# A change to a kernel

A Trainium2 kernel in raw Bass. Each change is traced through the code before it is run; then its result is given, and at the end why.

## The inputs

From the reference program:

~~~python
D_MODEL = 2048
BATCH = 1
SEQ = 256
DEPTH = 1
CHUNK = 64
N_MIXERS = 2
N_RWKV = (DEPTH + N_MIXERS - 1) // N_MIXERS
N_MAMBA = DEPTH // N_MIXERS
RWKV_HEAD = 64
RWKV_HEADS = D_MODEL // RWKV_HEAD
LORA_DECAY = 96
LORA_ICLR = 96
LORA_VALUE = 64
LORA_GATE = 256
GN_EPS = 64e-5
SSM_INNER = 2 * D_MODEL
SSM_HEAD = 64
SSM_HEADS = SSM_INNER // SSM_HEAD
SSM_GROUPS = 8
SSM_HPG = SSM_HEADS // SSM_GROUPS
SSM_STATE = 128
SSM_CONV = 4
SSM_BC = SSM_GROUPS * SSM_STATE
SSM_CONV_DIM = SSM_INNER + 2 * SSM_BC
SSM_PROJ = SSM_INNER + SSM_CONV_DIM + SSM_HEADS
FFN_HIDDEN = 5504
FFN_CONV = 3
RMS_EPS = 1e-6
N_MOD = 6
ATTN_WIDTH = D_MODEL // 2
HEAD_DIM = 64
N_Q_HEADS = ATTN_WIDTH // HEAD_DIM
N_KV_HEADS = 2
GROUP = N_Q_HEADS // N_KV_HEADS
KV_WIDTH = N_KV_HEADS * HEAD_DIM
WINDOW = 128
BLOCK = 128
RNN_WIDTH = D_MODEL - ATTN_WIDTH
RNN_HEAD_DIM = 128
N_RNN_HEADS = RNN_WIDTH // RNN_HEAD_DIM
MIX_WIDTH = ATTN_WIDTH + RNN_WIDTH
D_FF = 4 * D_MODEL
EPS = 1e-6
def setup_inputs(seed=0):
    out = dict(first_inputs(seed))
    for name, value in second_inputs(seed + 1).items():
        if name != "x":
            out[name + "_2"] = value
    return out
def setup_inputs(seed=0):
    import zlib
    import numpy as np
    out = dict(_drawn_inputs(seed))
    spreads = {}
    factors = {'rwkv_w1': 3.418,
     'rwkv_w2': 3.391,
     'rwkv_a0': 2.79,
     'rwkv_ln_b': 8.0,
     'ffn_conv_b': 8.0,
     'rnn_lb_logits_2': 8.0,
     'rnn_norm_gain_2': 2.827,
     'attn_sinks_2': 2.728,
     'attn_out_gain_2': 3.177}
    for name, (base, spread) in spreads.items():
        noise = np.random.default_rng([zlib.crc32(name.encode()), seed]).standard_normal(out[name].shape)
        drawn = base * np.exp(spread * noise) if base else spread * noise
        out[name] = jnp.asarray(drawn.astype(out[name].dtype))
    for name, factor in factors.items():
        out[name] = (out[name] * factor).astype(out[name].dtype)
    return out
~~~

## The kernel

This version passes the check below. Parts that the changes do not touch are left out, as marked.

~~~python
from contextlib import ExitStack
import numpy as np
import concourse.bass as bass
from concourse import mybir
ALU = mybir.AluOpType
ACT = mybir.ActivationFunctionType
AX = mybir.AxisListType.X
F32 = mybir.dt.float32
FR = mybir.dt.float32r
U32 = mybir.dt.uint32
P = 128
T = 256
# ... lines 13 to 34 left out
    at, out = 0, {}
# ... lines 36 to 45 left out
class Steps:
    def __init__(self, sem, names):
        self.sem, self.n = sem, len(names)
        self.place = {name: i + 1 for i, name in enumerate(names)}
    def __call__(self, b, name):
        return self.sem, b * self.n + self.place[name]
def weave(*streams):
    streams = [x for x in streams if x is not None]
    while streams:
        for x in list(streams):
            if next(x, "end") == "end":
                streams.remove(x)
# ... lines 58 to 66 left out
def two_blocks(nc, A):
    ctx = ExitStack()
    with ctx:
        def sem(name):
            return ctx.enter_context(nc.semaphore("s_" + name))
        def sb(stack, name, shape, dt=F32):
            return stack.enter_context(nc.sbuf_tensor(name, shape, dt))
# ... lines 74 to 130 left out
        end_r = len(stream)
# ... lines 132 to 135 left out
        end_f = len(stream)
        stream += flat(g_p)
        end_p = len(stream)
# ... lines 139 to 141 left out
        end_m = len(stream)
# ... lines 143 to 149 left out
        s_sc, s_bt, s_ga, s_gb = sem("sc"), sem("bt"), sem("ga"), sem("gb")
        s_sq, s_sqmm, s_ms, s_rt, s_rst = sem("sq"), sem("sqmm"), sem("ms"), sem("rt"), sem("rst")
# ... lines 152 to 154 left out
        s_rm, s_xn, s_pm, s_pg = sem("rm"), sem("xn"), sem("pm"), sem("pg")
        s_utz, s_ut, s_cv, s_cv1, s_cv2, s_sl, s_gv = (
            sem("utz"), sem("ut"), sem("cv"), sem("cv1"), sem("cv2"), sem("sl"), sem("gv"))
        s_fh, s_fl = sem("fh"), sem("fl")
        s_y0, s_y1, s_y2 = sem("y0"), sem("y1"), sem("y2")
        s_m64, s_lw0, s_lw1, s_z0 = sem("m64"), sem("lw0"), sem("lw1"), sem("z0")
        s_bi, s_kdd, s_kz, s_kd, s_vtp, s_vt, s_mk, s_am0 = (
# ... lines 162 to 176 stand in the diff
        gA = Steps(sem("gA"), "lb f q g ln it0 it1 it2 it3 p0 p1 L0_0 L0_1 p2 p3 p4 p5 p6 p7".split()
                   + "sq0 sq1 sq2 rt0 sq3 rt1 rt2 rt3".split())
        gV = Steps(sem("gV"), "lb0 lb2 lb3 lbr lb4 lb5 ff ky cs fc d0 d1 d2 d3 s0 p0 s1 p1".split()
                   + [x for n in range(1, 8) for x in ([f"s{n + 1}", f"p{n + 1}"] if n < 7 else [])
                      + [f"L{n}_{g}" for g in range(4)]]
                   + "rs0 rs1 rs2 rc0 om0 rs3 rc1 om1 rc2 om2 rc3 om3".split())
        hP = [Steps(sem(f"hP{k}"), "sc0 tr0 av0 sc1 tr1 av1".split()) for k in range(3)]
        hA = [Steps(sem(f"hA{k}"), "ex0 pr0 pt0 ex1 pr1 pt1 at".split()) for k in range(3)]
        hV = [Steps(sem(f"hV{k}"), "ss0 mx0 nm0 dn0 rc0 ss1 mx1 nm1 dn1 rc1".split()) for k in range(3)]
# ... lines 186 to 198 left out
        BT = sb(ctx, "BT", [P, 96])
        SC = sb(ctx, "SC", [P, 16])
        GA = sb(ctx, "GA", [P, 16])
        GB = sb(ctx, "GB", [P, 16])
        OMKA = sb(ctx, "OMKA", [P, 16])
        STA = sb(ctx, "STA", [P, T])
        RST = sb(ctx, "RST", [P, T])
# ... lines 206 to 212 stand in the diff
            if tag in "ab":
                ACC[tag] = sb(stack, f"ACC{tag}", [P, 2, 1024])
        def weight_rings(stack, tag):
# ... lines 216 to 221 left out
        SG = sb(st_a, "SG", [P, 2, T])
# ... lines 223 to 235 left out
        st_s = ExitStack()
        W2 = sb(st_s, "W2", [96, 256])
        A2 = sb(st_s, "A2", [96, 256])
        G2 = sb(st_s, "G2", [P, 2, 256])
# ... lines 240 to 258 stand in the diff
        Y1, Y2 = (z[:, 0:2, :].rearrange("p i t -> p (i t)") for z in (MX, XX))
        Y1i, Y2i = (z.rearrange("p (i t) -> p i t", i=2) for z in (Y1, Y2))
        st_b = ExitStack()
# ... lines 262 to 306 left out
        ident, ones, blk = cst("ident"), cst("ones"), cst("blk")
        lmask, istack, gmask = cst("lmask"), cst("istack"), cst("gmask")
        cwo, cbo = VOFF["ffn_conv_w"][0], VOFF["ffn_conv_b"][0]
        def b2(x):
            return x[:, :].rearrange("p (i t) -> p i t", i=2)
        def b4(x):
            return x[:, :].rearrange("p (m n) -> p m n", m=4)
        def b8(x):
            return x[:, :].rearrange("p (g t) -> p g t", g=8)
# ... lines 316 to 339 left out
        def barrier(e, tally, counted=True):
            if counted:
                e.drain().then_inc(s_bar, 1)
            e.wait_ge(s_bar, 4 * tally.up("bar"))
# ... lines 344 to 382 left out
        A_READ = {"z": (aA, "s1"), "a": (aA, "a1"), "n": (aV, "max"), "bt0": (aA, "bkt0"), "bt1": (aA, "bkt1"),
                  "g0": (aV, "gm0"), "g1": (aV, "gm1"), "g2": (aV, "gm2"), "g3": (aV, "gm3"), "bb": (aV, "bo"),
                  "bv": (aA, "uv1")}
        def a_bank(b, name):
            return banks[6 + (11 * b + A_USES.index(name)) % 2]
        def a_before(b, name):
            u = 11 * b + A_USES.index(name) - 2
            if u < 0:
# ... lines 391 to 397 stand in the diff
        def g_bank(name):
            return banks[6 + G_USES.index(name) % 2]
        def g_read(name):
# ... lines 401 to 404 left out
        head_streams = [((0, 3, 6), 0), ((1, 4, 7), 2), ((2, 5), 4)]
        at_done = {}
        for k, (tiles, base) in enumerate(head_streams):
# ... lines 408 to 414 stand in the diff
        for (a, a_end), (f1, f2) in zip(thirds, g_f):
# ... lines 416 to 422 stand in the diff
        for i, item in enumerate(stream):
            seen[i % RAWN] += 16 * len(item["parts"])
            landed.append((s_raw[i % RAWN], seen[i % RAWN]))
        def sync_program(sp):
            for i, item in enumerate(stream):
                slot = i % RAWN
                for tag, lo, hi, bar in ring_of:
# ... lines 430 to 442 left out
        def tensor_program(pe):
            tally = Tally()
# ... lines 445 to 472 left out
            def gemm(gm, acts, ready, limit):
                for g, chunks in enumerate(gm.groups):
                    nt = n_tiles(gm, g)
                    for ch in chunks:
# ... lines 477 to 480 left out
                        for kk_, k in enumerate(ch["ks"]):
                            if g == 0:
                                pe.wait_ge(*ready(k))
                            for t in range(nt):
# ... lines 485 to 488 left out
                                bank = banks[i % 7]
# ... lines 490 to 497 left out
            def stage_a(b):
                s, j0 = sets[b % 3], 2 * b
                AR, BKT, BO = s["AR"], s["BKT"], s["BO"]
                def take(name):
                    before = a_before(b, name)
                    if before:
                        pe.wait_ge(*before)
                    return a_bank(b, name)
                pe.wait_ge(s_lw0, 32 * b + 32)
                bank = take("z")
# ... lines 508 to 511 left out
                bank = take("a")
# ... lines 513 to 515 left out
                mm.then_inc(aP.sem, 1)
                yield
                yield
                pe.wait_ge(*aA(b, "sq"))
                pe.matmul(take("n")[:, :], blk, kp[:, :], start=True, stop=True).then_inc(aP.sem, 1)
# ... lines 521 to 526 left out
                pe.wait_ge(*aV(b, "bk"))
                for gg in range(2):
                    bank = take(f"bt{gg}")
                    for m in range(4):
# ... lines 531 to 545 stand in the diff
                bank = take("bv")
                for g in range(4):
                    mm = pe.transpose(bank[:, g * P:(g + 1) * P],
                                      HV[:, j0 + g // 2, 1 + P * (g % 2):1 + P * (g % 2) + P], ident)
                mm.then_inc(aP.sem, 1)
# ... lines 551 to 625 stand in the diff
                    if c < 3:
# ... lines 627 to 660 stand in the diff
                yield
            def heads(k):
# ... lines 663 to 692 left out
            def hgrn():
                def take(name):
                    before = g_before(name)
                    if before:
                        pe.wait_ge(*before)
                    return g_bank(name)
# ... lines 699 to 701 left out
                for g4 in range(4):
                    bank = take(f"it{g4}")
# ... lines 704 to 711 left out
                for g4 in range(4):
                    bank = take(f"d{g4}")
# ... lines 714 to 722 left out
                for li, h in levels:
# ... lines 724 to 727 left out
                    if li == 0:
                        ev = DE[:, 0, :].rearrange("p (b t) -> p b t", t=2 * h)
                        for g4 in range(2):
                            bank = take(f"L0_{g4}")
# ... lines 732 to 737 left out
                    else:
                        part = DE[:, li % 2, :].rearrange("p (g t) -> p g t", t=P)
                        for g4 in range(4):
                            bank = take(f"L{li}_{g4}")
# ... lines 742 to 783 left out
            barrier(pe, tally)
            walk(0)
# ... lines 786 to 792 stand in the diff
                weave(stage_t(r), stage_s(r - 1) if r else None, stage_a(r + 1) if r < 7 else None)
            weave(stage_s(7))
            barrier(pe, tally)
# ... lines 796 to 805 left out
            barrier(pe, tally)
            rms("p", ND)
            gemm(g_p, xc, lambda k: (s_xl, split_at["p"] + k + 1), g_p.end)
            barrier(pe, tally)
# ... lines 810 to 827 left out
        def scalar_program(act):
            tally = Tally()
# ... lines 830 to 891 left out
            def stage_a(b):
                s, j0 = sets[b % 3], 2 * b
                BKT, UV = s["BKT"], s["UV"]
# ... lines 895 to 901 left out
                act.wait_ge(*aP(b, "a"))
# ... lines 903 to 905 left out
                a.then_inc(aA.sem, 1)
                yield
                act.wait_ge(*aV(b, "kk"))
                act.activation(kp[:, :], kk[:, :], ACT.Square).then_inc(aA.sem, 1)
                yield
                act.wait_ge(*aV(b, "cum"))
                act.activation(pp[:, :], cum[:, :], ACT.Exp, scale=-KAPPA).then_inc(aA.sem, 1)
                yield
                act.wait_ge(*aG(b, "pm"))
                act.activation(pm[:, :], pm[:, :], ACT.Exp, scale=-KAPPA).then_inc(aA.sem, 1)
                act.activation(cum[:, :], cum[:, :], ACT.Exp, scale=KAPPA).then_inc(aA.sem, 1)
                act.wait_ge(*aV(b, "max"))
                act.activation(kp[:, :], kp[:, :], ACT.Sqrt).then_inc(aA.sem, 1)
                yield
                yield
# ... lines 921 to 931 stand in the diff
                for gg in range(2):
# ... lines 933 to 968 stand in the diff
                for c in range(4):
                    u0 = 64 if c % 2 == 0 else 0
# ... lines 971 to 984 stand in the diff
                yield
                act.wait_ge(*sV(b, "var"))
                act.activation(Y2, Y2, ACT.Sqrt).then_inc(sA.sem, 1)
                yield
                act.wait_ge(*sV(b, "nrm"))
                for i in range(2):
                    a = act.activation(Y1i[:, i, :], Y1i[:, i, :], ACT.Identity, scale=vec("rwkv_ln_w", j0 + i, 1),
                                       bias=vec("rwkv_ln_b", j0 + i, 1))
                a.then_inc(sA.sem, 1)
                yield
                yield
# ... lines 996 to 1096 left out
            barrier(act, tally)
# ... lines 1098 to 1100 left out
                    walk(j // 5)
                xa_hi("r", j)
            gemm(g_r, g_v.end, evac_to(to_r), mix_hook("k"))
# ... lines 1104 to 1113 stand in the diff
            for j in range(ND):
                act.activation(XB[:, j, 0:T], R[:, j, :], ACT.Copy).then_inc(s_xh, 1)
            gemm(g_o, lim, evac_to(to_r))
            rms("o", [R[:, j, :] for j in range(ND)], lambda j: (s_ev, g_o.tile_end))
# ... lines 1118 to 1206 left out
        def vector_program(dve):
            tally = Tally()
# ... lines 1209 to 1335 left out
            def split_all(stage, dst):
                for j in range(ND):
                    dve.wait_ge(s_xh, split_at[stage] + j + 1)
                    dve.tensor_tensor(dst(j)[:, T:2 * T], R[:, j, :], dst(j)[:, 0:T].bitcast(F32),
                                      ALU.subtract).then_inc(s_xl, 1)
            def stage_a(b):
                s, j0 = sets[b % 3], 2 * b
                AR, GM, BO, DM, DC = s["AR"], s["GM"], s["BO"], s["DM"], s["DC"]
                yield
                if b:
                    dve.wait_ge(*aV(b - 1, "bo"))
                for i in range(2):
                    d = dve.tensor_scalar(b2(kk)[:, i, :], K[:, j0 + i, :], vec("rwkv_k_k", j0 + i, 1), None,
                                          ALU.mult)
                d.then_inc(aV.sem, 1)
                dve.wait_ge(*aA(b, "s1"))
                dve.tensor_tensor_scan(cum[:, :], M64[:, :], sig[:, :], 0.0, ALU.mult, ALU.add).then_inc(aV.sem, 1)
                yield
                yield
                dve.wait_ge(*aP(b, "n"))
                dve.tensor_scalar(kp[:, :], a_bank(b, "n")[:, :], 1e-24, None, ALU.max).then_inc(aV.sem, 1)
                yield
                ends = b8(pp)[:, :, 63:64]
                dve.wait_ge(*aA(b, "pp"))
                dve.tensor_tensor(DM[:, :, :], ends.to_broadcast([P, 8, 2]),
                                  blk[:, None, 0:128:64].to_broadcast([P, 8, 2]), ALU.mult)
                dve.tensor_copy(DC[:, :, None], ends)
                if b > 2:
                    dve.wait_ge(*sP(b - 3, "y3"))
                dve.tensor_tensor(AR[:, :, 64:128], R[:, j0:j0 + 2, :].rearrange("p i (c t) -> p (i c) t", c=4),
                                  b8(pp), ALU.mult).then_inc(aV.sem, 1)
                yield
                dve.wait_ge(*aA(b, "rt"))
                dve.reciprocal(kp[:, :], kp[:, :]).then_inc(aV.sem, 1)
                dve.wait_ge(*aV(b, "rec"))
                dve.tensor_tensor(kk[:, :], kk[:, :], kp[:, :], ALU.mult).then_inc(aV.sem, 1)
                yield
                dve.wait_ge(*aA(b, "a1"))
                dve.wait_ge(*aV(b, "kkn"))
                for i in range(2):
                    d = dve.tensor_scalar(b2(kp)[:, i, :], b2(a_)[:, i, :], vec("rwkv_k_a", j0 + i, 1),
                                          OMKA[:, j0 + i:j0 + i + 1], ALU.mult, ALU.add)
                d.then_inc(aV.sem, 1)
                dve.wait_ge(*aA(b, "pm"))
                dve.scalar_tensor_tensor(out=AR[:, :, 0:64], in0=b8(kk), scalar=-1.0, in1=b8(pm), op0=ALU.mult,
                                         op1=ALU.mult).then_inc(aV.sem, 1)
                yield
# ... lines 1383 to 1390 stand in the diff
                yield
                for i in range(2):
                    d = dve.scalar_tensor_tensor(out=b2(BO)[:, i, :], in0=R[:, j0 + i, :],
                                                 scalar=vec("rwkv_r_k", j0 + i, 1), in1=b2(kp)[:, i, :],
# ... lines 1395 to 1434 stand in the diff
                    u1 = u0 + 64
# ... lines 1436 to 1448 stand in the diff
                            dve.tensor_tensor(STT[:, :, :], sv, ST[:, :, :], ALU.add).then_inc(sV.sem, 1)
                        else:
                            dve.tensor_copy(STT[:, :, :], sv).then_inc(sV.sem, 1)
                        dve.wait_ge(*sP(b, f"y{c}"))
                        dve.wait_ge(*sV(b, f"stt{c}"))
# ... lines 1454 to 1467 stand in the diff
                dve.wait_ge(*sV(b, "rec"))
                dve.tensor_tensor(Y1, Y1, Y2, ALU.mult).then_inc(sV.sem, 1)
                yield
# ... lines 1471 to 1477 stand in the diff
                bank = banks[2 * k]
                for n, tile in enumerate(tiles):
                    for hp in range(2):
# ... lines 1481 to 1488 left out
                        dve.scalar_tensor_tensor(out=SS[:, s, 128:384], in0=bank[:, 128:384], scalar=0.125,
                                                 in1=BI[:, hq, :], op0=ALU.mult,
                                                 op1=ALU.add).then_inc(hV[k].sem, 1)
# ... lines 1492 to 1626 left out
            barrier(dve, tally)
# ... lines 1628 to 1633 left out
                if j:
                    xa_lo("r", j - 1)
            gemm(g_r, g_v.end, evac_to(to_r), mix_hook("k"))
# ... lines 1637 to 1643 stand in the diff
            for r in range(8):
                weave(stage_t(r), stage_s(r - 1) if r else None, stage_a(r + 1) if r < 7 else None)
            weave(stage_s(7))
            barrier(dve, tally)
# ... lines 1648 to 1652 left out
            dve.tensor_scalar(GA[:, :], MOD[:, 64:80], 1.0, None, ALU.add).then_inc(s_ga, 1)
# ... lines 1654 to 1732 left out
        def gpsimd_program(pool):
            tally = Tally()
# ... lines 1735 to 1748 left out
            def residual(stage):
                pool.wait_ge(s_rst, rms_no[stage] + 1)
                for j in range(ND):
                    if j % 3 != 2:
                        u = mx_at[stage] + j
                        pool.wait_ge(*mx_done[u - 4])
                        pool.tensor_tensor(MX[:, u % 4, :], R[:, j, :], RST[:, :], ALU.mult).then_inc(s_rm, 1)
            def stage_a(b):
                j0, UV = 2 * b, sets[b % 3]["UV"]
                yield
                if b < 7:
                    pool.wait_ge(*aP(b, "a"))
                    load_wa(b + 1)
                yield
                pool.wait_ge(*aV(b, "cum"))
                pool.tensor_tensor(pm[:, :], cum[:, :], sig[:, :], ALU.subtract).then_inc(aG.sem, 1)
                yield
                yield
                yield
                pool.wait_ge(*aV(b, "kkn"))
                pool.wait_ge(*aA(b, "a1"))
                pool.tensor_tensor(sig[:, :], kk[:, :], a_[:, :], ALU.mult).then_inc(aG.sem, 1)
                yield
                pool.wait_ge(*aV(b, "kp"))
                pool.tensor_tensor(b2(kp), K[:, j0:j0 + 2, :], b2(kp), ALU.mult).then_inc(aG.sem, 1)
# ... lines 1774 to 1781 stand in the diff
                pool.memset(UV[64:128, :, 0, :], 0.0).then_inc(aG.sem, 1)
                pool.wait_ge(*aG(b, "zu0"))
                pool.memset(UV[0:64, :, 1, :], 0.0).then_inc(aG.sem, 1)
                yield
                yield
            def stage_s(b):
                for _ in range(13):
                    yield
                if b < 7:
                    pool.wait_ge(*sP(b, "g"))
                    load_g(b + 1)
                for _ in range(4):
                    yield
# ... lines 1795 to 1801 left out
            barrier(pool, tally)
            for stage in ("r", "k", "v"):
                for j in range(ND):
                    shifted(stage, j)
            barrier(pool, tally)
# ... lines 1807 to 1819 stand in the diff
            weave(stage_s(7))
            barrier(pool, tally)
# ... lines 1822 to 1824 left out
            barrier(pool, tally)
            barrier(pool, tally)
# ... lines 1827 to 1834 left out
            barrier(pool, tally)
# ... lines 1836 to 1850 left out
        at, n = COFF[name]
# ... lines 1852 to 1861 left out
    for lv in range(6):
# ... lines 1863 to 1908 left out
~~~

## The check

Each version is built for the chip and then run in the instruction-level simulator with its race detector on. The run must end, and the outputs must be finite and agree with the reference within bounds. A version can fail by a data race, a semaphore race, a deadlock, NaN or inf, wrong values, a read of memory that it has not written, or a refusal by the build. The simulator fills memory that was never written with NaN and refuses most reads of bytes that still belong to an earlier tile.

## Change 1, to the kernel above

~~~diff
--- before.py
+++ after.py
@@ -162,15 +162,14 @@
             sem("bi"), sem("kdd"), sem("kz"), sem("kd"), sem("vtp"), sem("vt"), sem("mk"), sem("am0"))
         s_out, s_pn = sem("out"), sem("pn")
         aP = Steps(sem("aP"), "z a n bt0 bt1 g0 g1 g2 g3 bb bv".split())
-        aA = Steps(sem("aA"), "s1 a1 sq pp pm cu rt bkd1 bkt0 bkt1 uv1".split())
+        aA = Steps(sem("aA"), "s1 a1 sq pp pm cu rt bkt0 bkt1 uv1".split())
         aV = Steps(sem("aV"), "kk cum max ar1 rec kkn kp ar0 bk1 bk bo1 gm0 gm1 gm2 gm3 bo".split())
         aG = Steps(sem("aG"), "pm ka kp zu0 zu".split())
         tP = Steps(sem("tP"), [f"{x}{lv}" for lv in range(6) for x in "wtq" if x != "t" or 0 < lv < 5])
-        tA = Steps(sem("tA"), ["ad"] + [f"{x}{lv}" for lv in range(6) for x in ("wd", "qd")])
         tV = Steps(sem("tV"), [f"{x}{lv}" for lv in range(6) for x in "wtq" if x != "t" or lv < 5])
         sP = Steps(sem("sP"), "u0 t0 s0 y0 u1 t1 s1 y1 u2 t2 s2 y2 u3 t3 y3 g m1 m2".split())
         sA = Steps(sem("sA"), "r0 r1 r2 r3 y1 sq rt ln".split())
-        sV = Steps(sem("sV"), ("u0 stt0 sd0 st0 u1 stt1 sd1 st1 u2 stt2 sd2 st2 u3 "
+        sV = Steps(sem("sV"), ("u0 stt0 sd0 st0 u1 stt1 sd1 st1 u2 stt2 sd2 u3 "
                                "mean var rec nrm add out").split())
         gP = Steps(sem("gP"), [f"it{g}" for g in range(4)] + [f"d{g}" for g in range(4)] + ["L0_0", "L0_1"]
                    + [f"L{n}_{g}" for n in range(1, 8) for g in range(4)] + "o0 o1 n0 o2 n1 o3 n2 n3".split())
@@ -206,7 +205,10 @@
         MX = sb(ctx, "MX", [P, 4, T])
         XX = sb(ctx, "XX", [P, 3, T])
         R = sb(ctx, "R", [P, ND, T])
-        banks = [ctx.enter_context(nc.psum_tensor(f"ps{i}", [P, 512], F32)) for i in range(8)]
+        pair_wt = ctx.enter_context(nc.psum_tensor("ps01", [P, 2, 512], F32))
+        pair_q = ctx.enter_context(nc.psum_tensor("ps23", [P, 2, 512], F32))
+        banks = [pair_wt[:, 0, :], pair_wt[:, 1, :], pair_q[:, 0, :], pair_q[:, 1, :]]
+        banks += [ctx.enter_context(nc.psum_tensor(f"ps{i}", [P, 512], F32)) for i in range(4, 8)]
         RAW, ACC, WH, WL = {}, {}, {}, {}
         def raw_ring(stack, tag):
             RAW[tag] = sb(stack, f"RAW{tag}", [P, RAWN, 2048])
@@ -240,19 +242,15 @@
         M64 = sb(st_s, "M64", [P, 512])
         sig, cum, pm, pp, a_, kk, kp = [sb(st_s, f"b{i}", [P, 512]) for i in range(7)]
         BK = sb(st_s, "BK", [P, 8, 128])
-        BKD = sb(st_s, "BKD", [P, 8, 2, 128])
-        AD = sb(st_s, "AD", [P, 8, 128])
         TS = sb(st_s, "TS", [P, 8, 64])
-        QS = sb(st_s, "QS", [P, 8, 64])
         WS = sb(st_s, "WS", [P, 8, 64])
-        WD = sb(st_s, "WD", [P, 8, 128])
+        QSS = [sb(st_s, f"QS{q}", [P, 8, 64]) for q in range(2)]
         ST = sb(st_s, "ST", [P, 2, 64])
         STT = sb(st_s, "STT", [P, 2, 64])
         SD = sb(st_s, "SD", [P, 2, 128])
         sets = [{n: sb(st_s, f"{n}{q}", shape) for n, shape in (
             ("AR", [P, 8, 128]), ("GM", [P, 16, 128]), ("BKT", [P, 8, 128]), ("UV", [P, 4, 2, 128]),
             ("BO", [P, 512]), ("DM", [P, 8, 2]), ("DC", [P, 8]))} for q in range(3)]
-        QDS = [sb(st_s, f"QD{q}", [P, 8, 128]) for q in range(2)]
         st_s.close()
         st_a.close()
         RS = RST[:, :].rearrange("p (m n) -> p m n", m=4)
@@ -391,7 +389,18 @@
                 return None
             steps, step = A_READ[A_USES[u % 11]]
             return steps(u // 11, step)
-        U_BANK, T_BANK, S_BANK = (4, 5, 4, 5), (5, 4, 5, 4), (4, 5, 4, None)
+        Y_BANK, U_BANK = banks[4], banks[5]
+        QUADRANTS = ([q for j in range(4) for q in ((j, 0), (4 + j, 64))]
+                     + [q for j in range(4) for q in ((4 + j, 0), (j, 64))])
+        def pair_at(pair, m, u0):
+            return pair[u0:u0 + 64, m // 4, 64 * (m % 4):64 * (m % 4) + 64]
+        def pair_all(pair):
+            return pair[:, :, 0:256].rearrange("p k (m t) -> p k m t", m=4)
+        def two4(x):
+            return x[:, :, :].rearrange("p (k m) t -> p k m t", k=2)
+        def gm_index(m, u0):
+            par = 0 if u0 else 1
+            return 2 * (4 * (m // 4) + 2 * (m // 2 % 2) + par) + m % 2
         levels = list(enumerate((128,) + LEVELS))
         G_USES = ([f"it{g}" for g in range(4)] + [f"d{g}" for g in range(4)] + ["L0_0", "L0_1"]
                   + [f"L{n}_{g}" for n in range(1, 8) for g in range(4)])
@@ -408,7 +417,6 @@
             for n, tile in enumerate(tiles):
                 at_done[tile] = hA[k](n, "at")
         bkv = BK[:, :, :].rearrange("p (g c) (s n) -> p g (c s) n", c=2, s=2)
-        adv = AD[:, :, :].rearrange("p (g h) n -> p g h n", h=2)
         QR, FR_, IR, GR = (PJ[:, 10 + 8 * n:18 + 8 * n, :] for n in range(4))
         de1 = DE[:, 1, :].rearrange("p (j t) -> p j t", j=8)
         f_uses = []
@@ -416,7 +424,7 @@
             for g, chunks in enumerate(f1.groups):
                 i0 = a + 2 * g
                 f_uses.append((i0, min(2, a_end - i0)))
-        ring_of = [("a", 0, end_r, 0), ("b", end_r, end_f, 4), ("c", end_f, end_p, 5), ("d", end_p, end_m, 7)]
+        ring_of = [("a", 0, end_r, 0), ("b", end_r, end_f, 3), ("c", end_f, end_p, 4), ("d", end_p, end_m, 6)]
         def tag_of(i):
             return next(tag for tag, lo, hi, _ in ring_of if lo <= i < hi)
         landed, seen = [], [0] * RAWN
@@ -531,15 +539,16 @@
                         mm = pe.transpose(bank[:, m * P:(m + 1) * P], BK[:, 4 * gg + m, :], ident)
                     mm.then_inc(aP.sem, 1)
                 yield
-                pe.wait_ge(*aA(b, "bkd1"))
                 pe.wait_ge(*aV(b, "ar0"))
-                for gg in range(4):
-                    bank = take(f"g{gg}")
+                for gg in range(2):
+                    bank = [take(f"g{2 * gg + h}") for h in range(2)]
                     for m in range(4):
-                        g, h = 2 * gg + m // 2, m % 2
-                        mm = pe.matmul(bank[:, m * P:(m + 1) * P], BKD[:, g, h, :], AR[:, g, :], start=True,
-                                       stop=True)
-                    mm.then_inc(aP.sem, 1)
+                        for h in range(2):
+                            o = slice(64 * h, 64 * h + 64)
+                            mm = pe.matmul(bank[h][:, m * P:(m + 1) * P], BK[o, 4 * gg + m, :], AR[o, 4 * gg + m, :],
+                                           start=True, stop=True)
+                            if m == 3:
+                                mm.then_inc(aP.sem, 1)
                     yield
                 pe.wait_ge(*aV(b, "bo1"))
                 pe.matmul(take("bb")[:, :], blk, BO[:, :], start=True, stop=True).then_inc(aP.sem, 1)
@@ -551,75 +560,71 @@
                 yield
                 yield
             def stage_t(b):
-                QD = QDS[b % 2]
-                yield
-                pe.wait_ge(*tA(b, "ad"))
+                GM, QS = sets[b % 3]["GM"], QSS[b % 2]
+                yield
+                pe.wait_ge(*aV(b, "gm3"))
+                if b:
+                    pe.wait_ge(*tV(b - 1, "q5"))
                 for lv in range(6):
                     if lv:
                         pe.wait_ge(*tV(b, f"t{lv - 1}"))
-                    elif b:
-                        pe.wait_ge(*tV(b - 1, "w5"))
-                    for m in range(8):
-                        mm = pe.matmul(banks[0][:, m * 64:(m + 1) * 64], AD[:, m, :],
-                                       istack if lv == 0 else TS[:, m, :], start=True, stop=True)
+                    for m, u0 in QUADRANTS:
+                        rows = slice(u0, u0 + 64)
+                        mm = pe.matmul(pair_at(pair_wt, m, u0), GM[rows, gm_index(m, u0), 0:64],
+                                       istack[rows, :] if lv == 0 else TS[rows, m, :], start=True, stop=True)
                     mm.then_inc(tP.sem, 1)
                     yield
-                    if 0 < lv < 5:
-                        pe.wait_ge(*tV(b, f"w{lv}"))
-                        pe.wait_ge(*tA(b, f"qd{lv - 1}"))
-                        for m in range(8):
-                            mm = pe.matmul(banks[1][:, m * 64:(m + 1) * 64], QD[:, m, :], WS[:, m, :],
-                                           start=True, stop=True)
-                        mm.then_inc(tP.sem, 1)
-                        yield
-                    pe.wait_ge(*tA(b, f"wd{lv}"))
+                    pe.wait_ge(*tV(b, f"w{lv}"))
                     if lv:
                         pe.wait_ge(*tV(b, f"q{lv - 1}"))
-                    elif b:
-                        pe.wait_ge(*tV(b - 1, "q5"))
-                    for m in range(8):
-                        mm = pe.matmul(banks[2][:, m * 64:(m + 1) * 64], WD[:, m, :],
-                                       istack if lv == 0 else QS[:, m, :], start=True, stop=True)
+                    if 0 < lv < 5:
+                        for m, u0 in QUADRANTS:
+                            rows = slice(u0, u0 + 64)
+                            mm = pe.matmul(pair_at(pair_wt, m, u0), QS[rows, m, :], WS[rows, m, :], start=True,
+                                           stop=True)
+                        mm.then_inc(tP.sem, 1)
+                    for m, u0 in QUADRANTS:
+                        rows = slice(u0, u0 + 64)
+                        mm = pe.matmul(pair_at(pair_q, m, u0), WS[rows, m, :],
+                                       istack[rows, :] if lv == 0 else QS[rows, m, :], start=True, stop=True)
                     mm.then_inc(tP.sem, 1)
+                    yield
                     yield
                 yield
             def stage_s(b):
                 s = sets[b % 3]
-                AR, GM, BKT, UV, QD = s["AR"], s["GM"], s["BKT"], s["UV"], QDS[b % 2]
-                yv = banks[3][:, :].rearrange("p (i c t) -> p i c t", i=2, c=4)
+                AR, GM, BKT, UV, QS = s["AR"], s["GM"], s["BKT"], s["UV"], QSS[b % 2]
+                yv = Y_BANK[:, :].rearrange("p (i c t) -> p i c t", i=2, c=4)
                 pe.wait_ge(*aA(b, "uv1"))
                 pe.wait_ge(*aG(b, "zu"))
                 pe.wait_ge(*aV(b, "gm3"))
                 if b:
-                    pe.wait_ge(*sV(b - 1, "var"))
+                    pe.wait_ge(*sV(b - 1, "out"))
                 for c in range(4):
                     par, cp = c % 2, c // 2
                     u0 = 64 if par == 0 else 0
                     u1 = u0 + 64
-                    bu, bt, bs = U_BANK[c], T_BANK[c], S_BANK[c]
                     if c:
                         pe.wait_ge(*sV(b, f"sd{c - 1}"))
                     for i in range(2):
                         g = i * 4 + c
                         if c:
-                            pe.matmul(banks[bu][u0:u1, i * P:(i + 1) * P], AR[:, g, 0:64], SD[:, i, :], start=True,
+                            pe.matmul(U_BANK[u0:u1, i * P:(i + 1) * P], AR[:, g, 0:64], SD[:, i, :], start=True,
                                       stop=False, skip_group_check=True)
                         for h in range(2):
-                            mm = pe.matmul(banks[bu][u0:u1, i * P + h * 64:i * P + h * 64 + 64],
-                                           GM[:, 2 * g + h, 0:64], UV[:, 2 * i + cp, par, h * 64:h * 64 + 64],
+                            o, k = i * P + h * 64, slice(64 * h, 64 * h + 64)
+                            mm = pe.matmul(U_BANK[u0:u1, o:o + 64], GM[:, 2 * g + h, 0:64], UV[:, 2 * i + cp, par, k],
                                            start=(c == 0), stop=True, skip_group_check=True)
                     mm.then_inc(sP.sem, 1)
                     yield
                     pe.wait_ge(*sA(b, f"r{c}"))
                     if c == 0:
-                        pe.wait_ge(*tA(b, "qd5"))
-                        if b:
-                            pe.wait_ge(*sV(b - 1, "out"))
+                        pe.wait_ge(*tV(b, "q5"))
                     for i in range(2):
                         for h in range(2):
-                            o = slice(i * P + h * 64, i * P + h * 64 + 64)
-                            mm = pe.matmul(banks[bt][u0:u1, o], QD[:, (i * 2 + cp) * 2 + h, u0:u1],
-                                           RS[:, 2 * i + h, :], start=True, stop=True)
+                            o = 256 + i * P + h * 64
+                            mm = pe.matmul(U_BANK[u0:u1, o:o + 64], QS[u0:u1, (i * 2 + cp) * 2 + h, :],
+                                           RS[u0:u1, 2 * i + h, :], start=True, stop=True)
                     mm.then_inc(sP.sem, 1)
                     yield
                     pe.wait_ge(*sV(b, f"u{c}"))
@@ -627,34 +632,32 @@
                         pe.wait_ge(*aA(b, "bkt1"))
                         for i in range(2):
                             for h in range(2):
-                                mm = pe.matmul(banks[bs][64 * h:64 * h + 64, i * 64:i * 64 + 64],
-                                               BKT[:, 4 * i + c, h * 64:h * 64 + 64],
-                                               UV[:, 2 * i + cp, par, h * 64:h * 64 + 64], start=True, stop=True)
+                                k = slice(64 * h, 64 * h + 64)
+                                mm = pe.matmul(U_BANK[k, i * 64:i * 64 + 64], BKT[:, 4 * i + c, k],
+                                               UV[:, 2 * i + cp, par, k], start=True, stop=True)
                         mm.then_inc(sP.sem, 1)
-                    if c == 0 and b:
-                        pe.wait_ge(*sA(b - 1, "y1"))
                     for i in range(2):
                         g = i * 4 + c
                         if c:
                             pe.matmul(yv[:, i, c, :], SD[:, i, :], AR[:, g, 64:128], start=True, stop=False,
                                       skip_group_check=True)
                         for h in range(2):
-                            mm = pe.matmul(yv[64 * h:64 * h + 64, i, c, :],
-                                           UV[:, 2 * i + cp, par, h * 64:h * 64 + 64], GM[:, 2 * g + h, 64:128],
+                            k = slice(64 * h, 64 * h + 64)
+                            mm = pe.matmul(yv[k, i, c, :], UV[:, 2 * i + cp, par, k], GM[:, 2 * g + h, 64:128],
                                            start=(c == 0), stop=True, skip_group_check=True)
                     mm.then_inc(sP.sem, 1)
                     yield
                 pe.wait_ge(s_lw1, 16 * b + 16)
                 for i in range(2):
                     for k in range(2):
-                        mm = pe.matmul(banks[5][:, i * T:(i + 1) * T], G2[:, k, i * P:(i + 1) * P], SG[:, k, :],
+                        mm = pe.matmul(U_BANK[:, i * T:(i + 1) * T], G2[:, k, i * P:(i + 1) * P], SG[:, k, :],
                                        start=(k == 0), stop=(k == 1))
                 mm.then_inc(sP.sem, 1)
                 pe.wait_ge(*sA(b, "y1"))
-                pe.matmul(banks[4][:, :], blk, Y1, start=True, stop=True).then_inc(sP.sem, 1)
+                pe.matmul(Y_BANK[:, :], blk, Y1, start=True, stop=True).then_inc(sP.sem, 1)
                 yield
                 pe.wait_ge(*sA(b, "sq"))
-                pe.matmul(banks[4][:, :], blk, Y2, start=True, stop=True).then_inc(sP.sem, 1)
+                pe.matmul(Y_BANK[:, :], blk, Y2, start=True, stop=True).then_inc(sP.sem, 1)
                 yield
                 yield
                 yield
@@ -786,7 +789,6 @@
             walk(2)
             for gm, which in ((g_r, "r"), (g_k, "k"), (g_v, "v")):
                 gemm(gm, xa, lambda k, which=which: (s_xl, split_at[which] + k + 1), g_v.end)
-            barrier(pe, tally)
             barrier(pe, tally)
             weave(stage_a(0))
             for r in range(8):
@@ -921,11 +923,6 @@
                 yield
                 yield
                 yield
-                act.wait_ge(*aV(b, "bk"))
-                if b:
-                    act.wait_ge(*aP(b - 1, "g3"))
-                act.activation(BKD[0:64, :, 0, :], BK[0:64, :, :], ACT.Copy)
-                act.activation(BKD[64:128, :, 1, :], BK[64:128, :, :], ACT.Copy).then_inc(aA.sem, 1)
                 yield
                 if b > 2:
                     act.wait_ge(*sP(b - 3, "y3"))
@@ -933,36 +930,13 @@
                     act.wait_ge(*aP(b, f"bt{gg}"))
                     act.activation(BKT[:, 4 * gg:4 * gg + 4, :], b4(a_bank(b, f"bt{gg}")),
                                    ACT.Copy).then_inc(aA.sem, 1)
-                for _ in range(4):
-                    yield
+                yield
+                yield
                 yield
                 bvv = b4(a_bank(b, "bv"))
                 act.wait_ge(*aP(b, "bv"))
                 act.activation(UV[0:64, :, 0, :], bvv[0:64], ACT.Copy)
                 act.activation(UV[64:128, :, 1, :], bvv[64:128], ACT.Copy).then_inc(aA.sem, 1)
-                yield
-            def stage_t(b):
-                GM, QD = sets[b % 3]["GM"], QDS[b % 2]
-                gv = GM[:, :, :].rearrange("p (g c h) n -> p g c h n", c=2, h=2)
-                act.wait_ge(*aV(b, "gm3"))
-                if b:
-                    act.wait_ge(*tP(b - 1, "w5"))
-                act.activation(adv[64:128, :, :, 64:128], gv[64:128, :, 0, :, 0:64], ACT.Copy)
-                act.activation(adv[0:64, :, :, 0:64], gv[0:64, :, 1, :, 0:64], ACT.Copy).then_inc(tA.sem, 1)
-                yield
-                for lv in range(6):
-                    yield
-                    act.wait_ge(*tV(b, f"w{lv}"))
-                    act.activation(WD[0:64, :, 0:64], WS[0:64, :, :], ACT.Copy)
-                    act.activation(WD[64:128, :, 64:128], WS[64:128, :, :], ACT.Copy).then_inc(tA.sem, 1)
-                    if 0 < lv < 5:
-                        yield
-                    yield
-                    act.wait_ge(*tV(b, f"q{lv}"))
-                    if lv == 0 and b > 1:
-                        act.wait_ge(*sP(b - 2, "y3"))
-                    act.activation(QD[0:64, :, 0:64], QS[0:64, :, :], ACT.Copy)
-                    act.activation(QD[64:128, :, 64:128], QS[64:128, :, :], ACT.Copy).then_inc(tA.sem, 1)
                 yield
             def stage_s(b):
                 j0 = 2 * b
@@ -971,14 +945,14 @@
                     u1 = u0 + 64
                     yield
                     act.wait_ge(*sP(b, f"u{c}"))
-                    act.activation(RS[u0:u1, :, :], banks[U_BANK[c]][u0:u1, 0:256].rearrange(
+                    act.activation(RS[u0:u1, :, :], U_BANK[u0:u1, 0:256].rearrange(
                         "p (m n) -> p m n", m=4), ACT.Copy).then_inc(sA.sem, 1)
                     yield
                     yield
                 act.wait_ge(*sP(b, "y3"))
                 if b:
                     act.wait_ge(*sV(b - 1, "out"))
-                act.activation(Y1, banks[3][:, :], ACT.Copy).then_inc(sA.sem, 1)
+                act.activation(Y1, Y_BANK[:, :], ACT.Copy).then_inc(sA.sem, 1)
                 yield
                 act.wait_ge(*sV(b, "mean"))
                 act.activation(Y2, Y1, ACT.Square).then_inc(sA.sem, 1)
@@ -1104,10 +1078,9 @@
             gemm(g_k, g_v.end, evac_to(to_k), mix_hook("v"))
             gemm(g_v, g_v.end, evac_to(to_v))
             barrier(act, tally)
-            barrier(act, tally)
             weave(stage_a(0))
             for r in range(8):
-                weave(stage_t(r), stage_s(r - 1) if r else None, stage_a(r + 1) if r < 7 else None)
+                weave(stage_s(r - 1) if r else None, stage_a(r + 1) if r < 7 else None)
             weave(stage_s(7))
             barrier(act, tally)
             lim = g_f[-1][1].end
@@ -1383,8 +1356,7 @@
                 dve.wait_ge(*aG(b, "ka"))
                 dve.wait_ge(*aA(b, "cu"))
                 if b:
-                    dve.wait_ge(*aA(b - 1, "bkd1"))
-                    dve.wait_ge(*aP(b - 1, "bt1"))
+                    dve.wait_ge(*aP(b - 1, "g3"))
                 dve.tensor_tensor(bkv[:, :, 1:3, :], halves(sig), halves(cum), ALU.mult).then_inc(aV.sem, 1)
                 dve.wait_ge(*aG(b, "kp"))
                 dve.tensor_tensor(bkv[:, :, 0:4:3, :], halves(kp), halves(cum), ALU.mult).then_inc(aV.sem, 1)
@@ -1395,40 +1367,44 @@
                                                  op0=ALU.mult, op1=ALU.mult)
                 d.then_inc(aV.sem, 1)
                 yield
-                for gg in range(4):
-                    yield
-                    dve.wait_ge(*aP(b, f"g{gg}"))
-                    dve.tensor_tensor(GM[:, 4 * gg:4 * gg + 4, :], b4(a_bank(b, f"g{gg}")),
-                                      gmask[:, None, :].to_broadcast([P, 4, 128]), ALU.mult).then_inc(aV.sem, 1)
+                for gg in range(2):
+                    yield
+                    for h in range(2):
+                        dve.wait_ge(*aP(b, f"g{2 * gg + h}"))
+                        dve.tensor_tensor(GM[:, 8 * gg + h:8 * gg + 8:2, :], b4(a_bank(b, f"g{2 * gg + h}")),
+                                          gmask[:, None, :].to_broadcast([P, 4, 128]), ALU.mult).then_inc(aV.sem, 1)
                 yield
                 dve.wait_ge(*aP(b, "bb"))
                 dve.tensor_tensor(b2(BO), b2(a_bank(b, "bb")), HV[:, j0:j0 + 2, 1:T + 1],
                                   ALU.mult).then_inc(aV.sem, 1)
                 yield
             def stage_t(b):
-                wide = istack[:, None, :].to_broadcast([P, 8, 64])
+                QS = QSS[b % 2]
+                wide = istack[:, None, None, :].to_broadcast([P, 2, 4, 64])
                 yield
                 for lv in range(6):
                     yield
-                    mask = lmask[:, 64 * lv:64 * lv + 64]
+                    mask = lmask[:, None, None, 64 * lv:64 * lv + 64].to_broadcast([P, 2, 4, 64])
                     dve.wait_ge(*tP(b, f"w{lv}"))
-                    dve.tensor_tensor(WS[:, :, :], b8(banks[0]), mask[:, None, :].to_broadcast([P, 8, 64]),
-                                      ALU.mult).then_inc(tV.sem, 1)
+                    dve.tensor_tensor(two4(WS), pair_all(pair_wt), mask, ALU.mult).then_inc(tV.sem, 1)
                     if lv == 0:
                         dve.wait_ge(*tV(b, "w0"))
-                        dve.tensor_tensor(TS[:, :, :], WS[:, :, :], wide, ALU.add).then_inc(tV.sem, 1)
-                    elif lv < 5:
-                        yield
+                        dve.tensor_tensor(two4(TS), two4(WS), wide, ALU.add).then_inc(tV.sem, 1)
+                    yield
+                    if 0 < lv < 5:
                         dve.wait_ge(*tP(b, f"t{lv}"))
-                        dve.tensor_tensor(TS[:, :, :], b8(banks[1]), TS[:, :, :], ALU.add).then_inc(tV.sem, 1)
+                        dve.tensor_tensor(two4(TS), pair_all(pair_wt), two4(TS), ALU.add).then_inc(tV.sem, 1)
                     yield
                     dve.wait_ge(*tP(b, f"q{lv}"))
-                    dve.tensor_tensor(QS[:, :, :], b8(banks[2]), QS[:, :, :] if lv else wide,
+                    if lv == 0 and b > 1:
+                        dve.wait_ge(*sP(b - 2, "y3"))
+                    dve.tensor_tensor(two4(QS), pair_all(pair_q), two4(QS) if lv else wide,
                                       ALU.add).then_inc(tV.sem, 1)
                 yield
             def stage_s(b):
                 s, j0 = sets[b % 3], 2 * b
                 UV, BO = s["UV"], s["BO"]
+                sv = U_BANK[:, 0:128].rearrange("p (i n) -> p i n", i=2)
                 for c in range(4):
                     par, cp = c % 2, c // 2
                     u0 = 64 if par == 0 else 0
@@ -1436,13 +1412,12 @@
                     yield
                     yield
                     dve.wait_ge(*sP(b, f"t{c}"))
-                    dve.tensor_copy(UV[u0:u1, cp:4:2, par, :], banks[T_BANK[c]][u0:u1, 0:256].rearrange(
+                    dve.tensor_copy(UV[u0:u1, cp:4:2, par, :], U_BANK[u0:u1, 256:512].rearrange(
                         "p (i n) -> p i n", i=2)).then_inc(sV.sem, 1)
                     yield
                     if c < 3:
                         dec = s["DC"][:, c:8:4, None].to_broadcast([P, 2, 64])
                         dm = s["DM"][:, c:8:4, :, None].to_broadcast([P, 2, 2, 64])
-                        sv = banks[S_BANK[c]][:, 0:128].rearrange("p (i n) -> p i n", i=2)
                         dve.wait_ge(*sP(b, f"s{c}"))
                         if c:
                             dve.wait_ge(*sV(b, f"st{c - 1}"))
@@ -1454,14 +1429,15 @@
                         dve.tensor_tensor(SD[:, :, :].rearrange("p i (h n) -> p i h n", h=2),
                                           STT[:, :, None, :].to_broadcast([P, 2, 2, 64]), dm,
                                           ALU.mult).then_inc(sV.sem, 1)
-                        dve.tensor_tensor(ST[:, :, :], STT[:, :, :], dec, ALU.mult).then_inc(sV.sem, 1)
+                        if c < 2:
+                            dve.tensor_tensor(ST[:, :, :], STT[:, :, :], dec, ALU.mult).then_inc(sV.sem, 1)
                 yield
                 dve.wait_ge(*sP(b, "m1"))
-                dve.scalar_tensor_tensor(out=Y1, in0=banks[4][:, :], scalar=-1.0 / 64, in1=Y1, op0=ALU.mult,
+                dve.scalar_tensor_tensor(out=Y1, in0=Y_BANK[:, :], scalar=-1.0 / 64, in1=Y1, op0=ALU.mult,
                                          op1=ALU.add).then_inc(sV.sem, 1)
                 yield
                 dve.wait_ge(*sP(b, "m2"))
-                dve.tensor_scalar(Y2, banks[4][:, :], 1.0 / 64, 64e-5, ALU.mult, ALU.add).then_inc(sV.sem, 1)
+                dve.tensor_scalar(Y2, Y_BANK[:, :], 1.0 / 64, 64e-5, ALU.mult, ALU.add).then_inc(sV.sem, 1)
                 yield
                 dve.wait_ge(*sA(b, "rt"))
                 dve.reciprocal(Y2, Y2).then_inc(sV.sem, 1)
@@ -1471,7 +1447,7 @@
                 dve.wait_ge(*sA(b, "ln"))
                 dve.tensor_tensor(Y1, Y1, BO[:, :], ALU.add).then_inc(sV.sem, 1)
                 dve.wait_ge(*sV(b, "add"))
-                dve.tensor_tensor(R[:, j0:j0 + 2, :], b2(banks[5]), Y1i, ALU.mult).then_inc(sV.sem, 1)
+                dve.tensor_tensor(R[:, j0:j0 + 2, :], b2(U_BANK), Y1i, ALU.mult).then_inc(sV.sem, 1)
                 yield
             def heads(k):
                 tiles, base = head_streams[k]
@@ -1637,7 +1613,6 @@
             gemm(g_k, g_v.end, evac_to(to_k), mix_hook("v"))
             gemm(g_v, g_v.end, evac_to(to_v))
             ada_finish()
-            barrier(dve, tally)
             barrier(dve, tally)
             dve.wait_ge(s_m64, 16)
             weave(stage_a(0))
@@ -1774,8 +1749,8 @@
                 yield
                 yield
                 yield
-                for _ in range(4):
-                    yield
+                yield
+                yield
                 if b > 2:
                     pool.wait_ge(*sP(b - 3, "y3"))
                 pool.wait_ge(*aG(b, "kp"))
@@ -1807,13 +1782,6 @@
             pool.dma_start(M64[:, :], A["m64"]).then_inc(s_m64, 16)
             load_wa(0)
             load_g(0)
-            pool.memset(BKD[:, :, :, :], 0.0)
-            pool.memset(AD[:, :, :], 0.0)
-            pool.memset(WD[:, :, :], 0.0)
-            pool.memset(QDS[0][:, :, :], 0.0)
-            pool.memset(QDS[1][:, :, :], 0.0)
-            pool.memset(RS, 0.0)
-            barrier(pool, tally)
             weave(stage_a(0))
             for r in range(8):
                 weave(stage_s(r - 1) if r else None, stage_a(r + 1) if r < 7 else None)
~~~

### Trace

1. Hunks in order.
- Steps: `aA` loses `bkd1`, `tA` goes, `sV` loses `st2`.
- Banks 0-3 become two [P,2,512] PSUM pairs.
- BKD, AD, WD, QDS go; QS becomes QSS[2].
- Y_BANK=banks[4], U_BANK=banks[5]; QUADRANTS, pair_at, gm_index are new.
- adv goes; `ring_of` barrier counts drop by one.
- PE stage_a: K=64 g matmuls, two banks per gg.
- PE stage_t: K=64 matmuls into the pairs.
- PE stage_s: u, t, s, g in bank 5; y, m1, m2 in bank 4.
- One barrier leaves each of four engines; Pool's memsets go.
- ACT: BKD copies and stage_t go.
- DVE: new BK wait, GM stride, pair reads, `st2` write goes.

2. Counts. aA increments: s1, a1, sq, pp, pm, cu, rt, bkt0, bkt1, uv1 = 10 names. tP per b: 6 w, 4 t, 6 q = 16, in order w, t, q; matches. tV: w, t (lv<5), q = 17; DVE emits w0,t0,q0, w1,t1,q1 ... w5,q5. sV: c=0,1 four each, c=2 u, stt, sd, c=3 u; 12 plus 6, and `st{c-1}` is asked only for c=1,2. aP g: at m==3, h=0 then h=1, giving g0..g3 in name order. Barrier counts 4,5,7 fall to 3,4,6 with one barrier gone everywhere. All agree.

3. Unwritten reads. BK: `bkv[..,1:3]` and `bkv[..,0:4:3]` cover all four slots. RS is read as `RS[u0:u1]`, exactly what ACT wrote for that c. The memset of RS is no longer needed. WS, TS, QS are written whole by DVE, WS and QS from `pair_all`, and QUADRANTS covers all 8 m on both halves, columns 0:256 of each bank. What the removed barrier ordered besides memsets: M64 has `s_m64`, load_wa `s_lw0`, load_g `s_lw1`. Those waits remain.

4. Indices. Old GM index 4gg+m = 2g+h. New `GM[8gg+h : 8gg+8 : 2]` element m is 2(4gg+m)+h; same layout. Contracting over BK rows 64h..64h+64 equals the zero-padded BKD product. Old AD[m], m=2g+h, took rows 64:128 from GM[4g+h] and rows 0:64 from GM[4g+2+h]. gm_index = 8(m//4)+4(m//2%2)+2par+h = 4g+2par+h, par=0 for u0=64. Values match.

5. Row tiles in the pairs. The Trainium skill, "PSUM — Partial Sum Buffer", states that different row tiles may not write the same bank at once, while different column tiles may; it also states collisions count per bank × quadrant. QUADRANTS first half: (j,0) into bank 0, (4+j,64) into bank 1; second half swaps. At the swap, (7,64) bank 1 partitions 64:128 is followed by (4,0) bank 1 partitions 0:64, and (3,0) bank 0 by (0,64) bank 0. Same bank, different row tile, no wait, but different quadrants, since output partitions equal the rows. Closed per quadrant, though not per bank. The g matmuls send h=0 and h=1 to separate banks; each take flips parity so g0,g2 share one bank and row tile, behind `a_before`.

6. Bank 5, t(c): row tile u0, output partitions u0:u1, preceded by `sA r{c}`, so u(c) has completed and ACT's read is done. s(c) waits `sV u{c}`, after DVE's read of 256:512. u(c+1) waits `sd{c}`, which follows `stt{c}` through `dve.wait_ge(*sV(b, f"stt{c}"))`. For c=3, g writes all of bank 5 after `sV u3`, which follows t3 and r3. u0 of b waits `out` of b-1, the reader of g. Written bits: start=(c==0) groups overwrite; for c>0 per i a start matmul then accumulation on its own columns, finished before the next i starts. Sound.

7. Bank 4. y(c) of b is after `sV(b-1,"out")`, which is after var and mean. m1 waits `sA y1`, m2 waits `sq`, which follows `mean`. Between y chunks nobody reads bank 4. No overlap found.

8. pair_wt. w(lv) waits `t{lv-1}` of tV: for lv=1, t0 follows w0's completion; for lv≥2, DVE's pair read. t(lv) waits `w{lv}`. w0 of b waits q5 of b-1; DVE q5 waited tP q5, for which PE waited tV w5. Closed. pair_q: q(lv) waits `q{lv-1}`, lv=0 covered by q5.

9. SBUF hazards in stage_t. DVE w(lv) overwrites WS after tP w(lv), which completes after PE's q(lv-1) since matmuls finish in order (the Trainium skill, "TensorE: Matmul & The Clock Gate"). DVE t0's read of WS precedes PE w1. DVE TS read-after-write: tP t(lv) follows PE's wait on tV t(lv-1). QS likewise by `q{lv-1}`; PE t(lv) reads QS before tP q(lv). QS reuse waits `sP(b-2,"y3")`. TS write at w0 of b follows PE w5 of b-1. GM rewrite at b: ar1 waits y3 of b-3, and PE's g waits `ar0`; PE stage_t(b-3) is earlier still. BK rewrite waits g3 of b-1, after both bt.

10. ST without `st2`. ST written at c=0 of b; last read is stt2 of b-1, completed before sd2. Last write st1 was awaited at c=2. Closed.

11. Deadlock question from the new interleave, per round r with S(r-1), A(r+1). Ticks count `next` calls. PE T: w0 at tick 2, q0 at 3, w1 at 5, t1/q1 at 6, w(lv) at 2+3lv, q5 at 18. DVE T: w0/t0 at tick 3, tick 4 empty, q0 at 5; the loop's leading yield ends tick 5, w1 at 6, t1 at 7, q1 at 8; w5 at 18, q5 at 20. PE tick 3 needs DVE tick 3's first item, which needs PE tick 2. PE tick 6 needs DVE w1 at tick 6, first in its tick. PE S: u0 tick 1, t0 2, s0/y0 3, u1 4; DVE S: u0 tick 3, stt0/sd0 tick 4. PE tick 3 runs T then S needing DVE tick 3 S, which needs t0 at PE tick 2. PE tick 4 S needs DVE tick 4 S, needing PE tick 3. Each dependence points backward. PE S g/m1 at tick 13 needs ACT y1, after y3 at tick 12. DVE mean at about 14.

12. Stage A interplay. DVE A: ar0 tick 7, bk 8, bo1 9, gm0/1 tick 11, gm2/3 tick 12, bo 13. The yields of PE stage_a before bt are partly in lines left out, so its ticks cannot be fixed. Both removed two ticks after bt (four g yields to two) on PE, ACT, DVE and Pool alike, and ACT kept the yield where bkd1 stood. take("g0") waits bkt0, g1 bkt1, as before the same chain. g2 needs gm0, one tick behind g0. The relative offsets hold; no cycle shows in printed lines.

13. Legality. DVE ops take one PSUM input, spanning two banks, four dims; the skill allows multi-bank reads. SBUF input pairs all start at partition 0. Matmul lhsT and rhs start on the same partition, 0 or 64. Eight banks in total; SBUF shrinks.

14. Weighing. No certain fault appears. The riskiest access is the row-tile swap in QUADRANTS, separated only by quadrant in `pair_at`; next the unverified tick alignment in step 12. A pass is forecast, with a PSUM conflict as the likeliest alternative.

Verdict before the run: it passes the check (chance of passing: 66 in 100).

### Result

The version passed the check. It also gave the right result on a Trainium2 chip.

## Why change 1 passed

A near version failed with a data race:

~~~text
PsumBankConflict: PSUM bank conflict (core 0): PE WRITE(ps5) and the earlier PE WRITE(ps5) both use PSUM bank 5, partitions 0-31, and nothing orders them: the earlier instruction is PE instruction #2066 and engine PE is only synchronized with PE instructions through #2060. PSUM collision: two Tensor Engine matmuls from different row tiles (stationary operands at SBUF partitions 0 and 64, tiling mode 64x64) write the same PSUM bank quadrant (partitions 0-63 and 0-63) without ordering. The PE array runs different row tiles of one tiling mode concurrently; on trn2 this is NRT error 1004 (PSUM_COLLISION) at 4 or more fp32 columns per matmul and silently wrong sums at 1-2 columns.
[cut]
~~~

From that version to this one (the hunks that bear on the fault; 4 others are left out):

~~~diff
--- before.py
+++ after.py
@@ -604,12 +606,12 @@
                     u1 = u0 + 64
                     if c:
-                        pe.wait_ge(*sV(b, f"st{c - 1}"))
+                        pe.wait_ge(*sV(b, f"sd{c - 1}"))
                     for i in range(2):
                         g = i * 4 + c
+                        if c:
+                            pe.matmul(U_BANK[u0:u1, i * P:(i + 1) * P], AR[:, g, 0:64], SD[:, i, :], start=True,
+                                      stop=False, skip_group_check=True)
                         for h in range(2):
                             o, k = i * P + h * 64, slice(64 * h, 64 * h + 64)
-                            if c:
-                                pe.matmul(U_BANK[u0:u1, o:o + 64], AR[k, g, 0:64], ST[k, i, :], start=True, stop=False,
-                                          skip_group_check=True)
                             mm = pe.matmul(U_BANK[u0:u1, o:o + 64], GM[:, 2 * g + h, 0:64], UV[:, 2 * i + cp, par, k],
                                            start=(c == 0), stop=True, skip_group_check=True)
@@ -1329,4 +1331,6 @@
                 ends = b8(pp)[:, :, 63:64]
                 dve.wait_ge(*aA(b, "pp"))
+                dve.tensor_tensor(DM[:, :, :], ends.to_broadcast([P, 8, 2]),
+                                  blk[:, None, 0:128:64].to_broadcast([P, 8, 2]), ALU.mult)
                 dve.tensor_copy(DC[:, :, None], ends)
                 if b > 2:
@@ -1414,13 +1418,18 @@
                     if c < 3:
                         dec = s["DC"][:, c:8:4, None].to_broadcast([P, 2, 64])
+                        dm = s["DM"][:, c:8:4, :, None].to_broadcast([P, 2, 2, 64])
                         dve.wait_ge(*sP(b, f"s{c}"))
                         if c:
                             dve.wait_ge(*sV(b, f"st{c - 1}"))
                             dve.tensor_tensor(STT[:, :, :], sv, ST[:, :, :], ALU.add).then_inc(sV.sem, 1)
-                            dve.wait_ge(*sP(b, f"y{c}"))
-                            dve.wait_ge(*sV(b, f"stt{c}"))
+                        else:
+                            dve.tensor_copy(STT[:, :, :], sv).then_inc(sV.sem, 1)
+                        dve.wait_ge(*sP(b, f"y{c}"))
+                        dve.wait_ge(*sV(b, f"stt{c}"))
+                        dve.tensor_tensor(SD[:, :, :].rearrange("p i (h n) -> p i h n", h=2),
+                                          STT[:, :, None, :].to_broadcast([P, 2, 2, 64]), dm,
+                                          ALU.mult).then_inc(sV.sem, 1)
+                        if c < 2:
                             dve.tensor_tensor(ST[:, :, :], STT[:, :, :], dec, ALU.mult).then_inc(sV.sem, 1)
-                        else:
-                            dve.tensor_tensor(ST[:, :, :], sv, dec, ALU.mult).then_inc(sV.sem, 1)
                 yield
                 dve.wait_ge(*sP(b, "m1"))
~~~

The rule concerns row tiles. The change moves several matmuls to 64-row operands. The message and the Trainium skill, "PSUM — Partial Sum Buffer", agree that two row tiles of one tiling mode must not write one bank quadrant unordered.

The near version broke this in the u step. `pe.matmul(U_BANK[u0:u1, o:o + 64], AR[k, g, 0:64], ST[k, i, :], ...)` ran with `k` at partition 0 for h=0 and at 64 for h=1. Both wrote partitions `u0:u1` of `banks[5]` with no wait between them. The message gives ps5, stationary operands at 0 and 64, and outputs 0-63 twice. That is likely c=1, the first chunk with `u0 = 0`. Different columns did not help.

This version issues one 128-row matmul, `AR[:, g, 0:64], SD[:, i, :]`. DVE builds `SD` from `STT` times `dm`, with `DM` masked by `blk`, and PE waits `sd{c - 1}`.

The remaining 64-row matmuls are kept apart. The g step uses `bank[h]`, one bank per row tile. `pair_at` and the t step write the partitions of their own rows, so different row tiles land in different quadrants. The skill's vendor quote forbids sharing a whole bank, while its measurement and the message count per quadrant. `QUADRANTS` relies on the latter, and the chip run was right.

The trace in hindsight. Step 5 decided it: it tested the pair and g matmuls per bank and quadrant. Step 6 covered the t matmuls of bank 5 but never noted that the u matmuls stay at 128 rows through `SD`, the place where the near version failed. Step 12 rested on left-out lines for the PE yields and on an unprinted `A_USES` order. Step 13 assumed that the build accepts the two-bank reads. The result settles both of those doubts. It also settles the checker's view of the `QUADRANTS` swap, which it accepts when separated by quadrant alone.

To carry over. When a zero-padded 128-row matmul is split into 64-row matmuls, list for each one its operand start partition, output bank and output partitions. Two different row tiles of one tiling mode that write the same bank and quadrant need a wait or an explicit drain between them, even on disjoint columns; separate banks or quadrants, or one 128-row matmul in their place, also serve.
